# A change to a kernel

A Trainium2 kernel in raw Bass for eight cores. Each change is traced through the code before it is run; then its result is given, and at the end why.

## The inputs

From the reference program:

~~~python
D_MODEL = 1024
BATCH = 1
SEQ = 512
DEPTH = 2
N_A_LAYERS = DEPTH // 2
CONV_WIDTH = 3
PATTERNS = ((128, 1), (512, 4), (2048, 16))
N_GROUPS = len(PATTERNS)
H_G = 8
HEAD_DIM = 64
D_FF = 4 * D_MODEL
EPS = 1e-5
ALIBI_MAX_BIAS = 8.0
NEG_INF = -1e30
kernel_name = 'yoco_shortconv_dilated_attn_trunk'
_drawn_inputs = setup_inputs
def setup_inputs(seed: int = 0) -> dict:
    key = jax.random.key(seed)
    ks = jax.random.split(key, 14)
    n_a = N_A_LAYERS
    n_b = DEPTH - N_A_LAYERS
    qw = N_GROUPS * H_G * HEAD_DIM
    f32 = jnp.float32
    nrm = lambda k, shape: jax.random.normal(k, shape, f32)
    return {
        'x': nrm(ks[0], (BATCH, SEQ, D_MODEL)),
        'norm_mix': 1.0 + 0.05 * nrm(ks[1], (DEPTH, D_MODEL)),
        'norm_mlp': 1.0 + 0.05 * nrm(ks[2], (DEPTH, D_MODEL)),
        'w_a_in': nrm(ks[3], (n_a, D_MODEL, 3 * D_MODEL)) * D_MODEL ** -0.5,
        'conv_w': nrm(ks[4], (n_a, CONV_WIDTH, D_MODEL)) * CONV_WIDTH ** -0.5,
        'w_a_out': nrm(ks[5], (n_a, D_MODEL, D_MODEL)) * D_MODEL ** -0.5,
        'norm_kv': 1.0 + 0.05 * nrm(ks[6], (D_MODEL,)),
        'w_kv': nrm(ks[7], (D_MODEL, 2 * qw)) * D_MODEL ** -0.5,
        'w_q': nrm(ks[8], (n_b, D_MODEL, qw)) * D_MODEL ** -0.5,
        'w_o': nrm(ks[9], (n_b, H_G * HEAD_DIM, D_MODEL)) * (H_G * HEAD_DIM) ** -0.5,
        'w_up': nrm(ks[10], (DEPTH, D_MODEL, D_FF)) * D_MODEL ** -0.5,
        'w_down': nrm(ks[11], (DEPTH, D_FF, D_MODEL)) * (0.5 * D_FF ** -0.5),
        'norm_final': 1.0 + 0.05 * nrm(ks[12], (D_MODEL,)),
    }
def setup_inputs(seed=0):
    import zlib
    import numpy as np
    out = dict(_drawn_inputs(seed))
    spreads = {}
    factors = {'norm_kv': 4.213}
    for name, (base, spread) in spreads.items():
        noise = np.random.default_rng([zlib.crc32(name.encode()), seed]).standard_normal(out[name].shape)
        drawn = base * np.exp(spread * noise) if base else spread * noise
        out[name] = __import__('jax').numpy.asarray(drawn.astype(out[name].dtype))
    for name, factor in factors.items():
        out[name] = (out[name] * factor).astype(out[name].dtype)
    return out
~~~

## The kernel

This version passes the check below. Parts that the changes do not touch are left out, as marked.

~~~python
from contextlib import ExitStack
import concourse.bass as bass
from concourse import mybir
F32 = mybir.dt.float32
F32R = mybir.dt.float32r
ALU = mybir.AluOpType
ACT = mybir.ActivationFunctionType
AX = mybir.AxisListType
P = 128
SEQ = 512
D = 1024
KC = D // P
FF = 4 * D
FC = FF // P
N_GROUPS, H_G, HEAD = 3, 8, 64
# ... lines 16 to 18 left out
CLASSES = 4
# ... lines 20 to 22 left out
WINDOW, FAR, HALO = 256, 64, 2
MAIN = WINDOW + FAR
LAGGED = FAR - 1
COLS = MAIN + 2 * LAGGED + HALO
LAGS = HALO + MAIN
STRIP = WINDOW // CLASSES
PITCH = (COLS + 15) // 16 * 16
ZONE = 2 * STRIP
# ... lines 31 to 37 left out
PANEL = KC * P
RAW_RING = 12
LOOK = 4
HI_RING = LOOK + 2
HALF = PANEL // 2
IN0 = 0
OUT0 = IN0 + 3 * KC
UP0 = OUT0 + KC
DOWN0 = UP0 + FC
TILE_PANELS = KC // 2
# ... lines 48 to 56 left out
DOWN1 = UP1 + UP1_TILES * TILE_PANELS
N_PANELS = DOWN1 + FC
H_PLACES, XQ_PLACES = KC * COLS // PANEL, 2 * KC * ZONE // PANEL
# ... lines 60 to 67 left out
BANKS = 4
U_IN = 0
U_OUT = U_IN + 3 * KC
U_UP0 = U_OUT + KC
U_DOWN0 = U_UP0 + FC
U_Q = U_DOWN0 + KC
U_K = U_Q + N_GROUPS
U_V = U_K + N_K
# ... lines 76 to 84 stand in the diff
EPSC = SLOPES + H_G
SHARED = EPSC + 1
N_CONST = SHARED + HALO
STAT_WIDTHS = (COLS, MAIN)
STAT_TILES = (0, P, NEAR0, NEAR0 + P, Q0)
# ... lines 90 to 92 left out
ALL, TOP, BOTTOM = slice(0, P), slice(0, STRIP), slice(STRIP, P)
V_GROUPS = (1, 2, 0)
# ... lines 95 to 102 stand in the diff
def turn_at(t):
    pair, rest = divmod(t - FIRST_SCORES, PAIR_EVERY)
# ... lines 105 to 109 left out
        place = free.pop(0)
# ... lines 111 to 114 left out
class Steps:
    def __init__(self):
        self.n = 0
# ... lines 118 to 124 stand in the diff
        ctx.enter_context(nc.sbuf_tensor("slab", [P, (nc.sbuf_usable_end - base - 128) // 4], F32))
        end = nc.sbuf_usable_end - 64
        def place(name, shape, dt, offset):
            size = 4
            for n in shape:
                size *= n
            after = offset + (size + 31) // 32 * 32
            assert after <= end, (name, after - end)
            return nc.alloc_sbuf_tensor_at(name, [P, *shape], dtype=dt, offset=offset), after
        h, at = place("h", [KC, COLS], F32, base)
        x_area = at
        h_raw, after_h = place("h_raw", [H_PLACES, PANEL], F32, base)
        h_lo, after_h = place("h_lo", [H_PLACES, PANEL], F32R, base)
        assert after_h <= at
        xn_hi_rows, at = place("xn_hi", [KC, PITCH], F32R, at)
# ... lines 140 to 151 stand in the diff
        sq_sum, at = place("sq_sum", [COLS], F32, at)
        sq, at = place("sq", [COLS], F32, at)
        tmp, at = place("tmp", [2, MAIN], F32, at)
        tmp2, at = place("tmp2", [COLS], F32, at)
        cst, at = place("cst", [N_CONST], F32, at)
        ones, at = place("ones", [P], F32, at)
        idn, at = place("idn", [P], F32, at)
        ms, at = place("ms", [STAT_COLS], F32, at)
        roots, at = place("roots", [STAT_COLS], F32, at)
        ms1, at = place("ms1", [1], F32, at)
        root1, at = place("root1", [1], F32, at)
        rstd1_sq, at = place("rstd1_sq", [1], F32, at)
        ss1, at = place("ss1", [3], F32, at)
        ss_final, at = place("ss_final", [2], F32, at)
        ms_first, at = place("ms_first", [1], F32, at)
        ss_head, at = place("ss_head", [H_G], F32, at)
        rec, at = place("rec", [H_G], F32, at)
# ... lines 169 to 176 stand in the diff
        mixed, at = place("mixed", [MAIN], F32, at)
        assert at <= z_end
        xkv, at = place("xkv", [KC, 2, MAIN], F32R, x_area)
        xkv_hi, xkv_lo = (xkv[:, :, n, :] for n in range(2))
        xq_area = at
        xq_hi, at = place("xq_hi", [KC, ZONE], F32R, at)
        xq_lo, at = place("xq_lo", [KC, ZONE], F32R, at)
        xq_raw, _ = place("xq_raw", [XQ_PLACES, PANEL], F32, xq_area)
        xq_w_lo, after_xq = place("xq_w_lo", [XQ_PLACES, PANEL], F32R, xq_area)
        assert max(at, after_xq) <= x_end
        k_t, at = place("k_t", [PAIRS, SCORES], F32, z_area)
        q_tok, at = place("q_tok", [2, WIDTH], F32, at)
        q_t, at = place("q_t", [PAIRS, N_GROUPS, ZONE], F32, at)
        prob, at = place("prob", [P_RING, SCORES], F32, at)
        prob_t, at = place("prob_t", [H_G, SCORES], F32, at)
        v_sb, at = place("v_sb", [BLOCKS, WIDTH], F32, at)
        o_hi, at = place("o_hi", [PAIRS, ZONE], F32R, at)
        o_lo, at = place("o_lo", [PAIRS, ZONE], F32R, at)
        dist_area = at
        far_dist, at = place("far_dist", [SCORES], F32, at)
        h_q, at = place("h_q", [KC, ZONE], F32, at)
        strip_area = at
        third_strip, at = place("third_strip", [KC, 2, STRIP], F32R, at)
        strip_part, at = place("strip_part", [WIDTH], F32, at)
        key_part, at = place("key_part", [2, FAR_KEYS], F32, at)
        assert at <= z_end
        xn1_hi, at = place("xn1_hi", [KC, ZONE], F32R, x_area)
        xn1_lo, at = place("xn1_lo", [KC, ZONE], F32R, at)
        assert at <= xq_area
        z1_hi, at = place("z1_hi", [FC, ZONE], F32R, z_area)
        z1_lo, at = place("z1_lo", [FC, ZONE], F32R, at)
        relu1, at = place("relu1", [2, HALF], F32, at)
        zz, at = place("zz", [2, HALF], F32, at)
        h2, at = place("h2", [D], F32, at)
        h2_gained, at = place("h2_gained", [D], F32, at)
        h2_sq, at = place("h2_sq", [D], F32, at)
        final, at = place("final", [D], F32, at)
        assert at <= dist_area
        h1_t, at = place("h1_t", [D], F32, dist_area)
        assert at <= strip_area
        gfin, at = place("gfin", [D], F32, strip_area)
        assert at <= z_end
        score_banks = ctx.enter_context(nc.psum_tensor("score_banks", [P, 2 * HALF], F32))
        turn_banks = ctx.enter_context(nc.psum_tensor("turn_banks", [P, 2 * HALF], F32))
        banks = [ctx.enter_context(nc.psum_tensor(f"bank{n}", [P, HALF], F32)) for n in range(BANKS)]
# ... lines 222 to 231 stand in the diff
        hi_done, lo_done, panel_done = sem("hi_done"), sem("lo_done"), sem("panel_done")
        act_freed, dve_freed = sem("act_freed"), sem("dve_freed")
        xhi_done, xn_ready = sem("xhi_done"), sem("xn_ready")
        zhi_done, z_ready = sem("zhi_done"), sem("z_ready")
        xkvhi_done, xkv_ready, xqhi_done, xq_ready = (sem(n) for n in ("xkvhi_done", "xkv_ready", "xqhi_done",
                                                                       "xq_ready"))
        mixed_ready, h_ready = sem("mixed_ready"), sem("h_ready")
        sq_step, sq_ready = sem("sq_step"), sem("sq_ready")
        x_squared = sem("x_squared")
        ss_done, std_done, inv_ready, inv_spread = (sem(n) for n in ("ss_done", "std_done", "inv_ready", "inv_spread"))
        rstd_taken = sem("rstd_taken")
        dve_step = sem("dve_step")
# ... lines 244 to 254 left out
        zz_ready, zt_done, z1hi_done, z1_ready = sem("zz_ready"), sem("zt_done"), sem("z1hi_done"), sem("z1_ready")
        down_half = sem("down_half")
        h2_ready, h2_squared, msf_ready, stdf_done = (sem(n) for n in ("h2_ready", "h2_squared", "msf_ready",
                                                                       "stdf_done"))
        h2g_ready, invf_ready = sem("h2g_ready"), sem("invf_ready")
        out_ready, out_done = sem("out_ready"), sem("out_done")
        def freed(u):
            by_act = [(U_UP0, U_DOWN0), (U_PV - 2, U_PV), (U_UP1, U_DOWN1)]
            count = sum(max(0, min(u + 1, end) - begin) for begin, end in by_act)
            if any(begin <= u < end for begin, end in by_act):
                return act_freed, count
# ... lines 266 to 279 stand in the diff
                        for n in range(count)]
        lo_by_place = [ap[:, n, :] for ap, count in ((w_lo, RAW_RING), (h_lo, H_PLACES), (xq_w_lo, XQ_PLACES))
                       for n in range(count)]
        def panel_raw(p):
            return raw_by_place[places[p][0]]
        def panel_lo(p):
# ... lines 286 to 292 stand in the diff
            return BOTTOM if rows == TOP else TOP
        def other_tile(first):
            return STAT_TILES.index(P + Q0 - first)
# ... lines 296 to 301 left out
        def by_lag(ap):
            return ap.rearrange("p (n i) -> p n i", n=HALO)
# ... lines 304 to 307 left out
        def _(sp):
            def load(p):
                place, before, _ = places[p]
                if p == H_PLACES_FROM:
                    sp.wait_ge(hq_ready, KC)
                if p == XQ_PLACES_FROM:
# ... lines 314 to 330 stand in the diff
                load(p)
                if p == DOWN0 + RAW_RING:
                    sp.dma_start(idn[:, :], ident).then_inc(idn_ready, 16)
                if p == Q_P0 + RAW_RING:
                    sp.dma_start(far_dist[:, :], dist).then_inc(dist_ready, 16)
            sp.wait_ge(panel_done, UP1 + 1)
            sp.dma_start(gfin[:, :], gain_final).then_inc(gfin_ready, 16)
            for n, cols in enumerate(OUT_PIECES):
                sp.wait_ge(out_ready, n + 1)
                sp.dma_start(out_q[:, cols], final[:, cols]).then_inc(out_done, 16)
            sp.wait_ge(out_done, 16 * len(OUT_PIECES))
        @block.tensor
        def _(pe):
# ... lines 344 to 361 left out
            def sums_of_squares(n):
                pe.wait_ge(sq_ready, n + 1)
                if n:
                    pe.wait_ge(rstd_taken, n)
                pe.matmul(stat[:, 0:STAT_WIDTHS[n]], ones[:, :], sq_sum[:, 0:STAT_WIDTHS[n]], start=True,
                          stop=True).then_inc(ss_done, 1)
            def sorted_sums_of_squares():
                pe.wait_ge(sq_ready, 3)
                pe.wait_ge(rstd_taken, 2)
                for col, t in enumerate(STAT_TILES):
                    mm = pe.matmul(stat[:, col:col + 1], sq[:, t:t + P], ones[:, 0:1], start=col == 0,
                                   stop=col == STAT_COLS - 1, skip_group_check=True)
                mm.then_inc(ss_done, 1)
            def spread():
                pe.wait_ge(inv_ready, 1)
                for col in SPREAD_TILES:
                    t = STAT_TILES[col]
                    mm = pe.matmul(stat[:, t:t + P], roots[:, col:col + 1].broadcast_to([P, P]), idn[:, :],
                                   start=True, stop=True)
                mm.then_inc(inv_spread, 1)
            pe.wait_ge(ones_ready, 1)
# ... lines 383 to 425 stand in the diff
                              ready0=KC).then_inc(panel_done, 1)
                if n == 1:
                    sums_of_squares(1)
            for j in range(KC):
                u = U_DOWN0 + j
# ... lines 431 to 437 stand in the diff
                                  ready0=KC).then_inc(panel_done, 1)
            def turn_queries(g):
# ... lines 440 to 442 left out
                for pair in range(PAIRS):
                    cols = slice(pair * P, (pair + 1) * P)
                    mm = pe.transpose(turn_banks[:, cols], q_tok[:, g % 2, cols], idn[:, :])
                mm.then_inc(q_turned, 1)
            pe.wait_ge(idn_ready, 16)
# ... lines 448 to 454 stand in the diff
                    k = 2 * q + c
                    if g == 0:
                        pe.wait_ge(xq_ready, k + 1)
                    mm = tokens_still(p, bank(u)[:, :], xq_hi[:, k, :], xq_lo[:, k, :], halves[c], first=k == 0,
                                      last=k == KC - 1)
                mm.then_inc(panel_done, 1)
# ... lines 461 to 481 left out
            def turn_probs(n):
# ... lines 483 to 486 left out
                for b in range(BLOCKS):
                    mm = pe.transpose(turn_banks[:, b * P:(b + 1) * P], prob[:, n % P_RING, b * P:(b + 1) * P],
                                      idn[:, :])
                mm.then_inc(t_done, 1)
            def attention_steps(t):
                if turn_at(t) is not None:
                    turn_probs(turn_at(t))
                if scores_at(t) is not None:
                    scores(scores_at(t))
# ... lines 496 to 502 stand in the diff
                                  hi_ready=xkvhi_done if t == 0 else None,
                                  ready=xkv_ready if t == 0 else None).then_inc(panel_done, 1)
                else:
                    both = bank(u)[:, 0:2 * keys].rearrange("p (a b) -> p a b", a=2)
                    for k in range(KC):
# ... lines 508 to 510 left out
                        mm = pe.matmul(bank(u)[:, 0:keys], panel_lo(p)[:, w], xkv_hi[:, k, 0:keys], start=False,
                                       stop=k == KC - 1, skip_group_check=True)
                    mm.then_inc(panel_done, 1)
                if t == 1:
                    turn_queries(N_GROUPS - 1)
# ... lines 516 to 522 stand in the diff
                        pe.wait_ge(*freed(u - BANKS))
                    if (g, part) in V_STRIPS:
                        if q == 0:
                            pe.wait_ge(strip_ready, 2)
                        for c in range(2):
# ... lines 528 to 530 left out
                            mm = pe.matmul(bank(u)[:, :], both, panel_lo(p)[:, halves[c]], start=False,
                                           stop=k == KC - 1)
                        continue
                    for c in range(2):
                        k = 2 * q + c
                        mm = tokens_still(p, bank(u)[:, :], xkv_hi[:, k, tokens], xkv_lo[:, k, tokens], halves[c],
                                          first=k == 0, last=k == KC - 1)
# ... lines 538 to 545 left out
            def attend(pair):
                u = U_PV + pair
                pe.wait_ge(*freed(u - BANKS))
                if pair == 0:
                    pe.wait_ge(*freed(U_PV - 1))
                    pe.wait_ge(*freed(U_PV - 3))
                pe.wait_ge(t_used, 2 * pair + 2)
                for b in range(BLOCKS):
                    for e in range(2):
                        n = 2 * pair + e
                        mm = pe.matmul(bank(u)[e * HEAD:(e + 1) * HEAD, 0:ZONE], v_sb[:, b, n * HEAD:(n + 1) * HEAD],
                                       prob_t[:, n, b * P:(b + 1) * P], start=b == 0, stop=b == BLOCKS - 1)
                mm.then_inc(pv_done, 1)
# ... lines 559 to 565 stand in the diff
                    if last and part == 0:
                        mm.then_inc(wo_half, 1)
                mm.then_inc(panel_done, 1)
# ... lines 569 to 577 left out
            for j in range(KC):
                if j % (KC // 2) == 0:
                    pe.wait_ge(h1a_ready if j == 0 else h1b_ready, 1)
                mm = pe.transpose(turn_banks[:, j * P:(j + 1) * P], h1_t[:, j * P:(j + 1) * P], idn[:, :])
                if j % (KC // 2) == KC // 2 - 1:
                    mm.then_inc(h1_turned, 1)
            def turn_z(n):
# ... lines 585 to 589 left out
                for i in range(HALF // P):
                    c = n % 2 * HALF + i * P
                    mm = pe.transpose(turn_banks[:, c:c + P], zz[:, n % 2, i * P:(i + 1) * P], idn[:, :])
                mm.then_inc(zt_done, 1)
            for n in range(UP1_TILES):
                u = U_UP1 + n
# ... lines 596 to 602 stand in the diff
                            pe.wait_ge(xn1_ready, k + 1)
                        mm = tokens_still(p, bank(u)[:, :], xn1_hi[:, k, :], xn1_lo[:, k, :], halves[c], first=k == 0,
                                          last=k == KC - 1)
                    mm.then_inc(panel_done, 1)
                if n:
                    turn_z(n - 1)
# ... lines 609 to 615 stand in the diff
            for k in range(FC - SPLIT_END):
                down(k, 0)
                down(k, 1).then_inc(panel_done, 1)
                if k == TILE_PANELS - 1:
                    turn_z(UP1_TILES - 1)
            for k in range(FC - SPLIT_END, FC):
                mm = down(k, 0)
            mm.then_inc(down_half, 1)
            for k in range(FC - SPLIT_END, FC):
                down(k, 1).then_inc(panel_done, 1)
        @block.scalar
        def _(act):
# ... lines 628 to 634 stand in the diff
                return act.activation(out, in_, ACT.Copy, scale=cst[:, gain + j:gain + j + 1])
            def root(n, to, width):
                act.wait_ge(ss_done, n + 1)
                act.activation(to[:, 0:width], stat[:, 0:width], ACT.Sqrt, scale=1.0 / D,
# ... lines 639 to 666 stand in the diff
                    act.copy(z_hi[:, j, :], mixed[:, :]).then_inc(zhi_done, 1)
            for j in range(KC):
                act.wait_ge(*freed(U_OUT + j))
                gained(xn_hi[:, j, 0:MAIN], h[:, j, 0:MAIN], GMLP0, j).then_inc(xhi_done, 1)
                hi_part(OUT0 + j + LOOK)
            for n in range(FC):
                p, u = UP0 + n, U_UP0 + n
                act.wait_ge(panel_done, p + 1)
# ... lines 675 to 789 left out
            for part in range(2):
                cols = slice(part * HALF, (part + 1) * HALF)
                act.wait_ge(h2_ready, part + 1)
                act.activation(h2_sq[:, cols], h2[:, cols], ACT.Square,
                               accum_out=ss_final[:, part:part + 1]).then_inc(h2_squared, 1)
# ... lines 795 to 799 left out
        def _(dve):
            steps = Steps()
            def step(ins):
                ins.then_inc(dve_step, steps.add())
# ... lines 804 to 810 stand in the diff
                return dve.scalar_tensor_tensor(out=lo, in0=in_, scalar=cst[:, gain + j:gain + j + 1],
                                                in1=hi.bitcast(F32), op0=ALU.mult, op1=ALU.subtract)
            def inverse_roots(root, mean, sums, offset=EPS, apart=False):
                dve.tensor_scalar(mean, sums, 1.0 / D, offset, ALU.mult, ALU.add).then_inc(dve_step, steps.add())
# ... lines 815 to 820 left out
                ins = dve.tensor_scalar(mean, mean, -0.5, 1.5, ALU.mult, ALU.add)
# ... lines 822 to 824 left out
                return dve.tensor_tensor(root, root, mean, ALU.mult)
            def inverse_rms(n):
                cols = slice(0, STAT_WIDTHS[n])
                dve.wait_ge(std_done, n + 1)
# ... lines 829 to 890 stand in the diff
                                      cst[:, SHARED:SHARED + HALO], ALU.mult).then_inc(dve_step, steps.add())
                    step(dve.tensor_scalar(conv[:, 0, :], cu[:, HALO:HALO + MAIN], tap[0], None, ALU.mult))
                    for lag in (1, 2):
                        far = LAGS + (HALO - lag) * FAR
                        dve.scalar_tensor_tensor(out=conv[:, lag, 0:WINDOW], in0=cu[:, HALO - lag:HALO - lag + WINDOW],
                                                 scalar=tap[lag], in1=conv[:, lag - 1, 0:WINDOW], op0=ALU.mult,
                                                 op1=ALU.add).then_inc(dve_step, steps.add())
                        step(dve.scalar_tensor_tensor(out=conv[:, lag, WINDOW:], in0=cu[:, far:far + FAR],
# ... lines 899 to 906 stand in the diff
                    dve.tensor_tensor(mixed[:, :], conv[:, 2, :], gate[:, :], ALU.mult).then_inc(mixed_ready, 1)
                    dve.wait_ge(mixed_ready, j + 1)
# ... lines 909 to 916 stand in the diff
                dve.tensor_tensor(h[:, j, 0:MAIN], h[:, j, 0:MAIN], bank(u)[:, 0:MAIN],
                                  ALU.add).then_inc(dve_freed, 1)
                dve.wait_ge(*freed(u))
                dve.wait_ge(xhi_done, KC + j + 1)
                gained_lo(xn_lo[:, j, 0:MAIN], h[:, j, 0:MAIN], GMLP0, j, xn_hi[:, j, 0:MAIN]).then_inc(xn_ready, 1)
                lo_part(OUT0 + j + LOOK)
            for n in range(FC):
                p, u = UP0 + n, U_UP0 + n
                dve.wait_ge(*freed(u))
# ... lines 926 to 1101 left out
        def _(pool):
# ... lines 1103 to 1131 left out
            for n, part in enumerate((xkv_hi, xkv_lo)):
                pool.tensor_copy(third_strip[:, :, n, :], part[:, :, P:P + STRIP].bitcast(F32)).then_inc(strip_ready, 1)
# ... lines 1134 to 1136 left out
            for part in range(2):
                cols = slice(part * HALF, (part + 1) * HALF)
                pool.wait_ge(h2_ready, part + 1)
                pool.tensor_tensor(h2_gained[:, cols], h2[:, cols], gfin[:, cols], ALU.mult).then_inc(h2g_ready, 1)
# ... lines 1141 to 1147 stand in the diff
    lag_2, lag_1 = ([t - lag for t in far] for lag in (2, 1))
    shared = [0.0, 0.0]
    for n, t in enumerate((lag_2[0], lag_1[0])):
# ... lines 1151 to 1162 left out
        half = by_class[:FAR // 2]
        return P + a, [a + i for i in half] + [a + 1 + i for i in half], (2 * P, 3 * P), (a, a + 1)
    return a, [-1] * (FAR - a) + list(range(a)), (0, WINDOW), (a, a + 1)
def kernel(x, norm_mix, norm_mlp, w_a_in, conv_w, w_a_out, norm_kv, w_kv, w_q, w_o, w_up, w_down, norm_final):
# ... lines 1167 to 1171 left out
        np.asarray(a) for a in (x, norm_mix, norm_mlp, w_a_in, conv_w, w_a_out, norm_kv, w_kv, w_q, w_o,
                                w_up, w_down, norm_final))
    def blocks(w, row, col, rows=D, width=P):
        return w[row:row + rows, col:col + width].reshape(rows // P, P, width).transpose(1, 0, 2)
    panels = []
# ... lines 1177 to 1184 left out
    for pair in range(PAIRS):
        for g in range(N_GROUPS):
            panels.append(blocks(w_kv, 0, g * 2 * WIDTH + pair * P))
    for g in V_GROUPS:
        panels += [blocks(w_kv, 2 * q * P, (2 * g + 1) * WIDTH, 2 * P, HALF) for q in range(TILE_PANELS)]
    panels += [w_o[0][pair * P:(pair + 1) * P] for pair in range(PAIRS)]
# ... lines 1191 to 1199 stand in the diff
        consts[:, n * KC:(n + 1) * KC] = gain.reshape(KC, P).T
    consts[:, SLOPES:SLOPES + H_G] = [-(2.0 ** -(n + 1)) for n in range(H_G)]
    consts[:, EPSC] = EPS
    gain_final = np.ascontiguousarray(np.broadcast_to(norm_final, (P, D)))
    in_maps = []
    for core in range(N_CORES):
        start, far, _, _ = core_tokens(core)
        window = list(range(start, start + WINDOW))
# ... lines 1208 to 1217 stand in the diff
        far_keys = keys[:FAR_KEYS]
        table = []
        for g, seen_by in ((1, far_keys), (2, far_keys[P:] + far_keys[:P]),
                           (0, keys[NEAR0:NEAR0 + NEAR_KEYS])):
            key = np.array(seen_by)[None, :]
            far_by = queries - key
# ... lines 1224 to 1230 stand in the diff
    build(nc, in_maps[0])
    r = run_bass_kernel_spmd(nc, in_maps, core_ids=list(range(N_CORES)))
    out = np.zeros((1, SEQ, D), f)
    for core in range(N_CORES):
        start, _, (begin, end), classes = core_tokens(core)
        for strip, c in enumerate(classes):
            tokens = slice(begin + c, end, CLASSES)
            first = strip * STRIP + (begin + c - start - strip) // CLASSES
            out[0, tokens] = r.results[core]["out_q"][first:first + (end - begin) // CLASSES]
    return out
~~~

## The check

Each version is built for the chip and then run in the instruction-level simulator with its race detector on. The run must end, and the outputs must be finite and agree with the reference within bounds. A version can fail by a data race, a semaphore race, a deadlock, NaN or inf, wrong values, a read of memory that it has not written, or a refusal by the build. The simulator fills memory that was never written with NaN and refuses most reads of bytes that still belong to an earlier tile.

## Change 1, to the kernel above

~~~diff
--- before.py
+++ after.py
@@ -76,9 +76,10 @@
 U_PV = U_V + 2 * N_GROUPS
 U_UP1 = U_PV + PAIRS
 U_DOWN1 = U_UP1 + UP1_TILES
-EARLY, FIRST_BANKS = 4, 6
+EARLY, FIRST_BANKS = 6, 7
+PIECES = (0, 1, 3, 5, 7, KC)
 WARM_UP = 12
-AHEAD = EARLY + HI_RING
+AHEAD, LEAD, LEADS = EARLY + 3, 4, LOOK + 1
 MIX0, GMLP0, GKV, MIX1, GMLP1 = (n * KC for n in range(5))
 TAPS = 5 * KC
 SLOPES = TAPS + 3 * KC
@@ -95,8 +96,14 @@
 V_TILES = (((0, ALL, 0), (P, TOP, 1)), ((Q0, BOTTOM, 1), (0, ALL, 2)), ((NEAR0, ALL, 3), (NEAR0 + P, ALL, 4)))
 V_STRIPS = ((0, 1), (1, 0))
 P_RING = 4
+SUMS_AT = KC - 3
 SQUARES_AT, SPREAD_AT = 3, 8
 FIRST_SCORES, PAIR_EVERY, TURN_AFTER = N_GROUPS, 5, 3
+def part_after(n):
+    if n < LEAD:
+        return AHEAD + n
+    p = n + LEADS
+    return p if AHEAD + LEAD <= p < OUT0 + LOOK else None
 def scores_at(t):
     pair, rest = divmod(t - FIRST_SCORES, PAIR_EVERY)
     return pair if rest == 0 and 0 <= pair < PAIRS else None
@@ -118,7 +125,7 @@
     def add(self):
         self.n += 1
         return 1
-def yoco_core(nc, x_t, weights, consts, dist, gain_final, ident, out_q):
+def yoco_core(nc, x_t, first, weights, consts, dist, gain_final, ident, out_q):
     ctx = ExitStack()
     with ctx:
         base = (nc.sbuf_base + 63) // 64 * 64
@@ -140,12 +147,16 @@
         xn_lo_rows, x_end = place("xn_lo", [KC, PITCH], F32R, at)
         xn_hi, xn_lo = (rows[:, :, 0:COLS] for rows in (xn_hi_rows, xn_lo_rows))
         z_area = x_end
+        x_sq, at = place("x_sq", [KC, COLS], F32, z_area)
+        early_hi, early_end = place("early_hi", [KC, EARLY * P], F32R, at)
         z_hi, at = place("z_hi", [FC, MAIN], F32R, z_area)
+        assert early_end <= at
         z_lo_area = at
         z_lo, z_end = place("z_lo", [FC, MAIN], F32R, at)
         ring_area = z_end
         w_raw, _ = place("w_raw", [RAW_RING, PANEL], F32, ring_area)
         w_lo, at = place("w_lo", [RAW_RING, PANEL], F32R, ring_area)
+        early_raw, early_lo = (ap[:, 0:EARLY, :].rearrange("p a b -> p (a b)") for ap in (w_raw, w_lo))
         w_hi, at = place("w_hi", [HI_RING, PANEL], F32R, at)
         rstd, at = place("rstd", [COLS], F32, at)
         rstd2, at = place("rstd2", [COLS], F32, at)
@@ -169,8 +180,6 @@
         mx, at = place("mx", [H_G], F32, at)
         negm, at = place("negm", [H_G], F32, at)
         scratch = z_lo_area + KC * MAIN * 4
-        x_sq, after_sq = place("x_sq", [KC, COLS], F32, z_area + KC * MAIN * 4)
-        assert after_sq <= z_lo_area
         cu, at = place("cu", [LAGS + HALO * FAR], F32, scratch)
         conv, at = place("conv", [3, MAIN], F32, at)
         gate, at = place("gate", [MAIN], F32, at)
@@ -222,10 +231,10 @@
         stat = turn_banks[:, HALF:]
         def sem(name):
             return ctx.enter_context(nc.semaphore(name))
-        half_ready = [sem(f"half_ready{n}") for n in range(EARLY)]
-        half_hi, half_lo = sem("half_hi"), sem("half_lo")
+        early_ready = [sem(f"early_ready{n}") for n in range(len(PIECES) - 1)]
+        early_hi_done, early_lo_done = sem("early_hi_done"), sem("early_lo_done")
         raw_ready = [sem(f"raw_ready{n}") for n in range(PLACES)]
-        x_ready = [sem(f"x_ready{n}") for n in range(KC)]
+        x_ready = [sem(f"x_ready{n}") for n in range(len(PIECES) - 1)]
         cst_ready, idn_ready, dist_ready, gfin_ready = (sem(n) for n in ("cst_ready", "idn_ready", "dist_ready",
                                                                          "gfin_ready"))
         ones_ready = sem("ones_ready")
@@ -266,14 +275,15 @@
             return dve_freed, u + 1 - count
         def bank(u):
             n = u % FIRST_BANKS
-            if u < U_OUT and n < 2:
-                return score_banks[:, n * HALF:(n + 1) * HALF]
+            if u < U_OUT and n in (0, 1, FIRST_BANKS - 1):
+                return (score_banks if n < 2 else turn_banks)[:, n % 2 * HALF:(n % 2 + 1) * HALF]
             return banks[(n if u < U_OUT else u) % BANKS]
         def held(u):
             if u < U_OUT:
                 return u - FIRST_BANKS
             if u < U_OUT + BANKS:
-                return max(t for t in range(U_OUT) if t % FIRST_BANKS >= 2 and t % FIRST_BANKS % BANKS == u % BANKS)
+                return max(t for t in range(U_OUT) if 2 <= t % FIRST_BANKS < FIRST_BANKS - 1
+                           and t % FIRST_BANKS % BANKS == u % BANKS)
             return u - BANKS
         places = panel_places()
         raw_by_place = [ap[:, n, :] for ap, count in ((w_raw, RAW_RING), (h_raw, H_PLACES), (xq_raw, XQ_PLACES))
@@ -286,7 +296,11 @@
             return lo_by_place[places[p][0]]
         def landed(p):
             place, _, uses = places[p]
-            return raw_ready[place], 16 * uses
+            return raw_ready[place], 16 * (uses - (place < EARLY))
+        def parts(p):
+            return p + 1 - EARLY
+        def piece(k):
+            return next(n for n, end in enumerate(PIECES[1:]) if k < end)
         def hi_slot(p):
             return p % HI_RING
         def other_half(rows):
@@ -314,17 +328,13 @@
                     sp.wait_ge(panel_done, K_P0)
                 if before is not None:
                     sp.wait_ge(panel_done, before + 1)
-                sp.dma_start(panel_raw(p), weights[p]).then_inc(raw_ready[place], 16)
-            def load_x(chunks):
-                for k in chunks:
-                    sp.dma_start(h[:, k, :], x_t[k]).then_inc(x_ready[k], 16)
-            def load_half(p, half, ready):
-                cols = slice(half * HALF, (half + 1) * HALF)
-                sp.dma_start(panel_raw(p)[:, cols], weights[p][:, cols]).then_inc(ready[p], 16)
+                sp.dma_start(panel_raw(p), weights[p - EARLY]).then_inc(raw_ready[place], 16)
             sp.dma_start(cst[:, :], consts).then_inc(cst_ready, 16)
-            for k in range(KC):
-                load_x([k])
-                load_half(k // 2, k % 2, raw_ready if k % 2 else half_ready)
+            for n, (begin, end) in enumerate(zip(PIECES, PIECES[1:])):
+                chunks = h[:, begin:end, :].rearrange("p a b -> p (a b)")
+                sp.dma_start(chunks, x_t[:, begin * COLS:end * COLS]).then_inc(x_ready[n], 16)
+                cols = slice(begin * EARLY * P, end * EARLY * P)
+                sp.dma_start(early_raw[:, cols], first[:, cols]).then_inc(early_ready[n], 16)
             for p in range(EARLY, RAW_RING):
                 load(p)
             for p in range(RAW_RING, N_PANELS):
@@ -383,43 +393,42 @@
             for n in range(WARM_UP):
                 pe.matmul(stat[:, 0:P], ones[:, :], ones[:, :], start=True, stop=True)
             def early(k, n):
-                col = k % 2 * HALF + n * P
-                return k // 2, slice(col, col + P), MAIN if n % 3 == 2 else COLS
+                return slice(n * P, (n + 1) * P), bank(U_IN + n)[:, 0:MAIN if n % 3 == 2 else COLS]
             for k in range(KC):
-                pe.wait_ge(hi_done if k % 2 else half_hi, k // 2 + 1)
+                pe.wait_ge(early_hi_done, k + 1)
                 pe.wait_ge(xhi_done, k + 1)
                 for n in range(EARLY):
-                    p, w, width = early(k, n)
-                    pe.matmul(bank(U_IN + n)[:, 0:width], w_hi[:, p, w], xn_hi[:, k, 0:width], start=k == 0, stop=False)
+                    w, out = early(k, n)
+                    pe.matmul(out, early_hi[:, k, w], xn_hi[:, k, 0:out.shape[1]], start=k == 0, stop=False)
                 pe.wait_ge(xn_ready, k + 1)
                 for n in range(EARLY):
-                    p, w, width = early(k, n)
-                    pe.matmul(bank(U_IN + n)[:, 0:width], w_hi[:, p, w], xn_lo[:, k, 0:width], start=False, stop=False)
-                pe.wait_ge(lo_done if k % 2 else half_lo, k // 2 + 1)
+                    w, out = early(k, n)
+                    pe.matmul(out, early_hi[:, k, w], xn_lo[:, k, 0:out.shape[1]], start=False, stop=False)
+                pe.wait_ge(early_lo_done, k + 1)
                 for n in range(EARLY):
-                    p, w, width = early(k, n)
-                    mm = pe.matmul(bank(U_IN + n)[:, 0:width], panel_lo(p)[:, w], xn_hi[:, k, 0:width], start=False,
-                                   stop=k == KC - 1)
+                    w, out = early(k, n)
+                    w = slice(k * EARLY * P + w.start, k * EARLY * P + w.stop)
+                    mm = pe.matmul(out, early_lo[:, w], xn_hi[:, k, 0:out.shape[1]], start=False, stop=k == KC - 1)
                     if k == KC - 1:
                         mm.then_inc(panel_done, 1)
+                if k == SUMS_AT:
+                    sums_of_squares(0)
             for n in range(EARLY, 3 * KC):
                 p, u, width = IN0 + n, U_IN + n, MAIN if n % 3 == 2 else COLS
-                pe.wait_ge(lo_done, p + 1)
+                pe.wait_ge(lo_done, parts(p))
                 if held(u) >= 0:
                     pe.wait_ge(*freed(held(u)))
                 weights_still(p, bank(u)[:, 0:width], xn_hi, xn_lo, range(KC), slice(0, width)).then_inc(panel_done, 1)
-                if n == EARLY:
-                    sums_of_squares(0)
             for j in range(KC):
                 p, u = OUT0 + j, U_OUT + j
-                pe.wait_ge(lo_done, p + 1)
+                pe.wait_ge(lo_done, parts(p))
                 pe.wait_ge(*freed(held(u)))
                 weights_still(p, bank(u)[:, 0:MAIN], z_hi, z_lo, range(KC), slice(0, MAIN),
                               hi_ready=zhi_done if j == 0 else None,
                               ready=z_ready if j == 0 else None).then_inc(panel_done, 1)
             for n in range(FC):
                 p, u = UP0 + n, U_UP0 + n
-                pe.wait_ge(lo_done, p + 1)
+                pe.wait_ge(lo_done, parts(p))
                 pe.wait_ge(*freed(u - BANKS))
                 weights_still(p, bank(u)[:, 0:MAIN], xn_hi, xn_lo, range(KC), slice(0, MAIN),
                               hi_ready=xhi_done if n == 0 else None, ready=xn_ready if n == 0 else None,
@@ -431,7 +440,7 @@
                 pe.wait_ge(*freed(u - BANKS))
                 for q in range(FC // KC):
                     p = DOWN0 + j * (FC // KC) + q
-                    pe.wait_ge(lo_done, p + 1)
+                    pe.wait_ge(lo_done, parts(p))
                     weights_still(p, bank(u)[:, 0:MAIN], z_hi, z_lo, range(q * KC, (q + 1) * KC), slice(0, MAIN),
                                   first=q == 0, last=q == FC // KC - 1, hi_ready=zhi_done if j == 0 else None,
                                   ready=z_ready if j == 0 else None,
@@ -448,7 +457,7 @@
             for t in range(N_Q):
                 p, (g, q) = Q_P0 + t, divmod(t, TILE_PANELS)
                 u = U_Q + g
-                pe.wait_ge(lo_done, p + 1)
+                pe.wait_ge(lo_done, parts(p))
                 if q == 0:
                     pe.wait_ge(*freed(u - BANKS))
                 for c in range(2):
@@ -496,7 +505,7 @@
             for t in range(N_K):
                 p, u, g = K_P0 + t, U_K + t, t % N_GROUPS
                 first, keys = (NEAR0, NEAR_KEYS) if g == 0 else (0, FAR_KEYS)
-                pe.wait_ge(lo_done, p + 1)
+                pe.wait_ge(lo_done, parts(p))
                 pe.wait_ge(*freed(u - BANKS))
                 if g == 0:
                     weights_still(p, bank(u)[:, 0:keys], xkv_hi, xkv_lo, range(KC), slice(first, first + keys),
@@ -516,7 +525,7 @@
                 attention_steps(t)
             for t in range(N_V):
                 p, (g, q) = V_P0 + t, divmod(t, TILE_PANELS)
-                pe.wait_ge(lo_done, p + 1)
+                pe.wait_ge(lo_done, parts(p))
                 for part, (first, _, _) in enumerate(V_TILES[g]):
                     u, tokens = U_V + 2 * g + part, slice(first, first + P)
                     if q == 0:
@@ -559,7 +568,7 @@
             def project(pair):
                 p, last = WO0 + pair, pair == PAIRS - 1
                 pe.wait_ge(o_ready, pair + 1)
-                pe.wait_ge(lo_done, p + 1)
+                pe.wait_ge(lo_done, parts(p))
                 for part in range(2):
                     mm = tokens_still(p, score_banks[:, halves[part]], o_hi[:, pair, :], o_lo[:, pair, :], halves[part],
                                       first=False, last=last, skip_group_check=True)
@@ -596,7 +605,7 @@
                 pe.wait_ge(*freed(u - BANKS))
                 for q in range(TILE_PANELS):
                     p = UP1 + n * TILE_PANELS + q
-                    pe.wait_ge(lo_done, p + 1)
+                    pe.wait_ge(lo_done, parts(p))
                     for c in range(2):
                         k = 2 * q + c
                         if n == 0:
@@ -609,7 +618,7 @@
             for part in range(2):
                 pe.wait_ge(*freed(U_DOWN1 + part - BANKS))
             def down(k, part):
-                pe.wait_ge(lo_done, DOWN1 + k + 1)
+                pe.wait_ge(lo_done, parts(DOWN1 + k))
                 pe.wait_ge(z1_ready, k // (HALF // P) + 1)
                 return tokens_still(DOWN1 + k, bank(U_DOWN1 + part)[:, :], z1_hi[:, k, :], z1_lo[:, k, :], halves[part],
                                     first=k == 0, last=k == FC - 1)
@@ -628,7 +637,7 @@
             def hi_part(p):
                 if p < N_PANELS:
                     act.wait_ge(*landed(p))
-                    if p >= HI_RING:
+                    if p >= EARLY + HI_RING:
                         act.wait_ge(panel_done, p - HI_RING + 1)
                     act.copy(w_hi[:, hi_slot(p), :], panel_raw(p)).then_inc(hi_done, 1)
             def gained(out, in_, gain, j):
@@ -639,28 +648,22 @@
                                bias=cst[:, EPSC:EPSC + 1]).then_inc(std_done, 1)
             act.wait_ge(ones_ready, 1)
             act.activation(roots[:, 0:1], ones[:, 0:1], ACT.Sqrt)
-            def first_hi(p, half, ready, done):
-                cols = slice(half * HALF, (half + 1) * HALF)
-                act.wait_ge(ready[p], 16)
-                act.copy(w_hi[:, p, cols], panel_raw(p)[:, cols]).then_inc(done, 1)
-            def x_hi(chunks):
-                for k in chunks:
-                    act.wait_ge(x_ready[k], 16)
-                    gained(xn_hi[:, k, :], h[:, k, :], MIX0, k).then_inc(xhi_done, 1)
             act.wait_ge(cst_ready, 16)
             for k in range(KC):
-                x_hi([k])
-                if k % 2:
-                    first_hi(k // 2, 1, raw_ready, hi_done)
-                else:
-                    first_hi(k // 2, 0, half_ready, half_hi)
+                if k in PIECES:
+                    act.wait_ge(x_ready[piece(k)], 16)
+                gained(xn_hi[:, k, :], h[:, k, :], MIX0, k).then_inc(xhi_done, 1)
+                if k in PIECES:
+                    act.wait_ge(early_ready[piece(k)], 16)
+                cols = slice(k * EARLY * P, (k + 1) * EARLY * P)
+                act.copy(early_hi[:, k, :], early_raw[:, cols]).then_inc(early_hi_done, 1)
                 act.activation(x_sq[:, k, :], h[:, k, :], ACT.Square).then_inc(x_squared, 1)
             for p in range(EARLY, AHEAD):
                 hi_part(p)
             root(0, rstd, COLS)
             for n in range(3 * KC):
-                if n + LOOK >= AHEAD:
-                    hi_part(IN0 + n + LOOK)
+                if part_after(n) is not None:
+                    hi_part(part_after(n))
                 if n % 3 == 2:
                     j = n // 3
                     act.wait_ge(mixed_ready, j + 1)
@@ -804,7 +807,7 @@
                 dve.wait_ge(dve_step, steps.n)
             def lo_part(p):
                 if p < N_PANELS:
-                    dve.wait_ge(hi_done, p + 1)
+                    dve.wait_ge(hi_done, parts(p))
                     dve.tensor_tensor(panel_lo(p), panel_raw(p), w_hi[:, hi_slot(p), :].bitcast(F32),
                                       ALU.subtract).then_inc(lo_done, 1)
             def gained_lo(lo, in_, gain, j, hi):
@@ -829,62 +832,39 @@
                 step(inverse_roots(rstd[:, cols], rstd2[:, cols], stat[:, cols]))
                 step(dve.tensor_tensor(rstd2[:, cols], rstd[:, cols], rstd[:, cols], ALU.mult))
                 dve.sem_inc(rstd_taken, 1)
-            def evict_gate(u):
-                dve.tensor_tensor(gate[:, :], bank(u)[:, 0:MAIN], rstd[:, 0:MAIN], ALU.mult).then_inc(dve_freed, 1)
-            def first_lo(p, half, hi_ready, done):
-                cols = slice(half * HALF, (half + 1) * HALF)
-                dve.wait_ge(hi_ready, p + 1)
-                dve.tensor_tensor(panel_lo(p)[:, cols], panel_raw(p)[:, cols], w_hi[:, p, cols].bitcast(F32),
-                                  ALU.subtract).then_inc(done, 1)
-            def x_lo(chunks):
-                for k in chunks:
-                    dve.wait_ge(xhi_done, k + 1)
-                    gained_lo(xn_lo[:, k, :], h[:, k, :], MIX0, k, xn_hi[:, k, :]).then_inc(xn_ready, 1)
+            def add_squares(k):
+                dve.wait_ge(x_squared, k + 1)
+                return dve.tensor_tensor(sq_sum[:, :], sq_sum[:, :] if k > 1 else x_sq[:, 0, :], x_sq[:, k, :], ALU.add)
             dve.wait_ge(cst_ready, 16)
             for k in range(KC):
-                x_lo([k])
-                if k % 2:
-                    first_lo(k // 2, 1, hi_done, lo_done)
-                else:
-                    first_lo(k // 2, 0, half_hi, half_lo)
-            lo_part(EARLY)
-            for k in range(1, KC):
-                dve.wait_ge(x_squared, k + 1)
-                ins = dve.tensor_tensor(sq_sum[:, :], sq_sum[:, :] if k > 1 else x_sq[:, 0, :], x_sq[:, k, :], ALU.add)
-                if k < KC - 1:
-                    step(ins)
-            ins.then_inc(sq_ready, 1)
-            lo_part(EARLY + 1)
+                dve.wait_ge(xhi_done, k + 1)
+                gained_lo(xn_lo[:, k, :], h[:, k, :], MIX0, k, xn_hi[:, k, :]).then_inc(xn_ready, 1)
+                cols = slice(k * EARLY * P, (k + 1) * EARLY * P)
+                dve.wait_ge(early_hi_done, k + 1)
+                dve.tensor_tensor(early_lo[:, cols], early_raw[:, cols], early_hi[:, k, :].bitcast(F32),
+                                  ALU.subtract).then_inc(early_lo_done, 1)
+                if k >= 2:
+                    step(add_squares(k - 1))
+            add_squares(KC - 1).then_inc(sq_ready, 1)
+            for p in range(EARLY, AHEAD):
+                lo_part(p)
+            inverse_rms(0)
             for n in range(3 * KC):
                 (j, part), u = divmod(n, 3), U_IN + n
                 tap = [cst[:, TAPS + k * KC + j:TAPS + k * KC + j + 1] for k in range(3)]
                 sums = bank(u)
                 dve.wait_ge(panel_done, IN0 + n + 1)
-                if n == 0:
-                    dve.tensor_copy(tmp2[:, :], sums[:, 0:COLS]).then_inc(dve_freed, 1)
-                    dve.wait_ge(*freed(u))
-                elif part == 0:
+                if part == 0:
                     dve.tensor_tensor(tmp2[:, :], sums[:, 0:COLS], rstd2[:, :], ALU.mult).then_inc(dve_freed, 1)
                     dve.wait_ge(*freed(u))
                 elif part == 1:
-                    times, ready = sums, dve_freed
-                    if j == 0:
-                        dve.tensor_tensor(tmp2[:, :], tmp2[:, :], sums[:, 0:COLS], ALU.mult).then_inc(dve_freed, 1)
-                        for p in range(EARLY + 2, AHEAD):
-                            lo_part(p)
-                        dve.wait_ge(*freed(u))
-                        inverse_rms(0)
-                        dve.wait_ge(panel_done, IN0 + n + 2)
-                        evict_gate(u + 1)
-                        times, ready = rstd2, dve_step
-                        steps.add()
                     body = COLS - HALO
-                    dve.tensor_tensor(cu[:, HALO:LAGS], tmp2[:, 0:MAIN], times[:, 0:MAIN],
+                    dve.tensor_tensor(cu[:, HALO:LAGS], tmp2[:, 0:MAIN], sums[:, 0:MAIN],
                                       ALU.mult).then_inc(dve_step, steps.add())
                     dve.tensor_tensor(by_lag(cu[:, LAGS:])[:, :, 1:], by_lag(tmp2[:, MAIN:body]),
-                                      by_lag(times[:, MAIN:body]), ALU.mult).then_inc(dve_step, steps.add())
-                    dve.tensor_tensor(cu[:, 0:HALO], tmp2[:, body:], times[:, body:COLS],
-                                      ALU.mult).then_inc(ready, 1)
+                                      by_lag(sums[:, MAIN:body]), ALU.mult).then_inc(dve_step, steps.add())
+                    dve.tensor_tensor(cu[:, 0:HALO], tmp2[:, body:], sums[:, body:COLS],
+                                      ALU.mult).then_inc(dve_freed, 1)
                     dve.wait_ge(dve_step, steps.n)
                     dve.wait_ge(*freed(u))
                     dve.tensor_tensor(by_lag(cu[:, LAGS:])[:, :, 0], cu[:, WINDOW:WINDOW + HALO],
@@ -899,8 +879,7 @@
                                                       scalar=tap[lag], in1=conv[:, lag - 1, WINDOW:], op0=ALU.mult,
                                                       op1=ALU.add))
                 else:
-                    if j:
-                        evict_gate(u)
+                    dve.tensor_tensor(gate[:, :], sums[:, 0:MAIN], rstd[:, 0:MAIN], ALU.mult).then_inc(dve_freed, 1)
                     dve.wait_ge(*freed(u))
                     if j:
                         dve.wait_ge(z_ready, j)
@@ -909,8 +888,8 @@
                     dve.wait_ge(zhi_done, j + 1)
                     dve.tensor_tensor(z_lo[:, j, :], mixed[:, :], z_hi[:, j, :].bitcast(F32),
                                       ALU.subtract).then_inc(z_ready, 1)
-                if n + LOOK >= AHEAD:
-                    lo_part(IN0 + n + LOOK)
+                if part_after(n) is not None:
+                    lo_part(part_after(n))
             for j in range(KC):
                 u = U_OUT + j
                 dve.wait_ge(panel_done, OUT0 + j + 1)
@@ -1141,7 +1120,7 @@
 def build(nc, arrays):
     ins = {n: nc.dram_tensor(n, a.shape, F32, kind="ExternalInput").ap() for n, a in arrays.items()}
     out_q = nc.dram_tensor("out_q", (ZONE, D), F32, kind="ExternalOutput").ap()
-    yoco_core(nc, ins["x_t"], ins["weights"], ins["consts"], ins["dist"], ins["gain_final"], ins["ident"], out_q)
+    yoco_core(nc, ins["x_t"], ins["first"], ins["weights"], ins["consts"], ins["dist"], ins["gain_final"], ins["ident"], out_q)
 def core_columns(core):
     start, far, _, _ = core_tokens(core)
     window = list(range(start, start + WINDOW))
@@ -1191,9 +1170,8 @@
     for n in range(UP1_TILES):
         panels += [blocks(w_up[1], 2 * q * P, n * HALF, 2 * P, HALF) for q in range(TILE_PANELS)]
     panels += [w_down[1][k * P:(k + 1) * P] for k in range(FC)]
-    weights = np.stack([p.reshape(P, PANEL) for p in panels])
-    first = weights[:EARLY].reshape(EARLY, P, KC, P).transpose(1, 2, 0, 3)
-    weights[:EARLY] = first.reshape(P, EARLY, PANEL).transpose(1, 0, 2)
+    first = np.stack([p.reshape(P, KC, P) for p in panels[:EARLY]], axis=2).reshape(P, KC * EARLY * P)
+    weights = np.stack([p.reshape(P, PANEL) for p in panels[EARLY:]])
     consts = np.zeros((P, N_CONST), f)
     gains = (norm_mix[0], norm_mlp[0], norm_kv, norm_mix[1], norm_mlp[1])
     for n, gain in enumerate(gains + tuple(conv_w[0])):
@@ -1208,10 +1186,10 @@
         columns, shared = core_columns(core)
         consts = consts.copy()
         consts[:, SHARED:SHARED + HALO] = shared
-        x_t = np.zeros((KC, P, COLS), f)
+        x_t = np.zeros((P, KC, COLS), f)
         for c, t in enumerate(columns):
             if 0 <= t < SEQ:
-                x_t[:, :, c] = x[0, t].reshape(KC, P)
+                x_t[:, :, c] = x[0, t].reshape(KC, P).T
         keys = far + [t for r in range(2) for t in window[r::CLASSES]]
         keys += [t for i in range(2, WINDOW, CLASSES) for t in window[i:i + 2]]
         queries = np.array(keys[Q0:Q0 + ZONE])[:, None]
@@ -1224,7 +1202,7 @@
             seen = (key >= 0) & (far_by >= 0) & (far_by <= P * DILATIONS[g]) & (far_by % DILATIONS[g] == 0)
             table.append(np.where(seen, far_by, MASKED))
         in_maps.append({
-            "x_t": x_t, "weights": weights, "consts": consts, "dist": np.concatenate(table, axis=1).astype(f),
+            "x_t": x_t.reshape(P, KC * COLS), "first": first, "weights": weights, "consts": consts, "dist": np.concatenate(table, axis=1).astype(f),
             "gain_final": gain_final, "ident": np.eye(P, dtype=f),
         })
     nc = bacc.Bacc("TRN2", target_bir_lowering=False, num_devices=1)
~~~

### Trace

1. Hunks in order.
- Constants: EARLY 4→6, FIRST_BANKS 6→7, PIECES (0,1,3,5,7,8), AHEAD = 9, LEAD 4, LEADS 5. New SUMS_AT = 5 and `part_after`.
- `yoco_core` gains the DRAM input `first`.
- SBUF: `x_sq` moves to `z_area`, `early_hi` follows it, and `early_raw`/`early_lo` are flat views of places 0..5. The old `x_sq` placement goes.
- Semaphores: `early_ready` (5), `early_hi_done`, `early_lo_done`, `x_ready` (5).
- `bank`/`held`: `turn_banks[:, 0:HALF]` becomes a seventh bank. `landed`, `parts` and `piece` change or appear.
- SP: piecewise loads, and `weights[p - EARLY]`.
- PE: early loop over 6 units, `sums_of_squares(0)` after k = 5, and every `lo_done` wait through `parts`.
- ACT: `hi_part` threshold 12, new early loop, `part_after`.
- DVE: new early loop, squares interleaved, j = 0 special case removed, `part_after`.
- Host: `first`, shortened `weights`, `x_t` as [P, KC·COLS].

2. Space. COLS = 320 + 126 + 2 = 448. `x_sq` takes 8·448·4 = 14336 bytes, `early_hi` 8·768·4 = 24576, together 38912. `z_hi` takes 32·320·4 = 40960, so `assert early_end <= at` holds. `early_raw` has 6·1024 = 6144 columns, equal to KC·EARLY·P = 8·768. The outer layout does not grow.

3. Host data. `np.stack([... (P, KC, P)], axis=2)` gives (P, KC, 6, P), so chunk k of unit n starts at column k·768 + n·128. PE reads `early_lo` at `k * EARLY * P + w.start`, and `early_hi[:, k, w]` with w = n·128, which match. `x_t[:, :, c] = x[0, t].reshape(KC, P).T` is (P, KC), and the flat slice `begin * COLS:end * COLS` matches the contiguous `h` rows. `weights` starts at panel 6, and `load` uses `p - EARLY`. The later host name `first` in the output loop is assigned after `in_maps` is built. Inside the PE block `first` is a local, while SP reads the parameter.

4. Load waits. `k in PIECES` holds for 0, 1, 3, 5, 7, with `piece` 0, 1, 2, 3, 4. Chunks 2, 4 and 6 are covered by the wait one trip before on ACT. DVE reads `h` after `xhi_done` and `early_raw` after `early_hi_done`, both raised behind those waits. DVE writes `early_lo[k]` over `early_raw[k]`, and the only other reader, the ACT copy of k, has raised `early_hi_done` to k+1. Each DMA piece has its own semaphore, waited at its full 16.

5. Does SP overwrite early weights too soon, now that place 0 mixes panels? `load(12)` waits for `panel_done` of the place's earlier user; `panel_places` is partly left out. If place i belongs first to panel i, the load of place 0 needs `panel_done` 1. That is raised by the k = 7, n = 0 matmul. The matmuls still to come read columns 5376..6143, all in place 5 (5120..6143). Place 4 ends at 5119, holding chunks up to k = 6. The Trainium skill's page "TensorE: Matmul & The Clock Gate" states that matmuls start and complete in program order, so all reads of places 0..4 are finished. Place 5 needs `panel_done` 6, raised by the last early matmul. DVE's reads came before the PE's `early_lo_done` wait. Closed.

6. Semaphore values. Places 0..5 no longer raise `raw_ready` on their first use; `16 * (uses - (place < EARLY))` gives 16 for a second use. Places 6..11 keep 16 for the first. `hi_done` and `lo_done` now start at panel 6: `parts(6)` = 1, `parts(12)` = 7. ACT emits 6, 7, 8; then n = 0..3 give 9..12; n = 4..7 give none; n = 8 gives 13; n = 22 gives 27; n = 23 gives 28, rejected by `p < OUT0 + LOOK` = 28. The output loop starts at `OUT0 + 0 + LOOK` = 28. Each panel appears once, in order, and DVE uses the same list.

7. The w_hi ring. Panels 6..11 fill slots 0..5 for the first time, since the early weights now use `early_hi`. Panel 12 reuses slot 0 after `panel_done` 7, so panel 6 is finished; the PE wait on `lo_done` for panel 6 also puts DVE's read before it. Panel 27 waits for 22, which covers panel 21 in the same slot 3.

8. Can PE stall for ever at k = 5? `sums_of_squares(0)` waits for `sq_ready` 1, raised by `add_squares(7)`. DVE needs `xhi_done`, `early_hi_done` and `x_squared` up to 8; ACT's early loop needs only DMA. Neither waits on PE. ACT then does 6..8, with no `panel_done` wait since p < 12, and `root(0)` gets `ss_done` 1. DVE's `lo_part(6..8)` needs `hi_done` 1..3, and `inverse_rms(0)` needs `std_done` 1. PE resumes k = 6, 7. No cycle.

9. Later cycles. At n = 3 ACT waits for `panel_done` 7; panel 6 needs `lo_done` 1, present before the loop, and `held(6)` = -1. Panel 7 needs unit 0 freed. Panel 13 needs `lo_part(13)` after DVE's n = 8, which needs `panel_done` 9 and `zhi_done` 3. ACT reaches that copy after `hi_part(13)`, needing `panel_done` 8 and the landing of 13, whose load waits for 2 at the place order of step 5. Panel 24 needs n = 19 finished, that is 20 panels. The lead of five leaves slack everywhere.

10. Banks. Units mod 7: 0, 1 score halves; 2, 3, 4, 5 map to banks 2, 3, 0, 1; 6 is the lower turn bank. `stat` is the upper one, `turn_banks[:, HALF:]`, another 2 KiB bank, so ACT and DVE reading `stat` beside panel 6 do not collide. The stat matmul inside the open groups clears bits only in its own bank, by the skill's PSUM page. At the handover `held(24..27)` = 18, 19, 23, 17, the last users of banks 0..3. The wait for `freed(23)` at unit 26 is `dve_freed` 24 and covers unit 20 in the turn bank too.

11. DVE arithmetic. `inverse_rms(0)` precedes n = 0 with both `step` calls, so `rstd` and `rstd2` are complete. Unit 0 gives sums·rstd², unit 1 multiplies by raw sums, and the gate takes rstd, the same product as the removed j = 0 branch. `dve_freed` rises once per unit: part 0, the third `cu` product of part 1, and the gate. That makes 24 against `freed(u)` = u+1. The special `steps.add()` went with its increment. Between squares, `step(add_squares(k - 1))` waits for k = 1..6 before `sq_sum` is read again.

12. Overlay of `z_hi` on `x_sq` and `early_hi`. In the mix stage `z_hi[:, 0..7, :]` covers 10240 bytes, only `x_sq`. ACT writes it after `mixed_ready`, behind every DVE read of the squares. `early_hi` starts at byte 14336, reached by `z_hi` row 11 only in the MLP stage, after ACT waits on `panel_done` of a later panel, so PE has finished it. The scratch from `z_lo_area` onwards lies outside.

13. No fault was found. The riskiest new access is SP's reload of places 0..5, whose contents now belong to chunks, not panels. `sp.wait_ge(panel_done, before + 1)` closes it, given ordered matmul completion. The residual doubt is the left-out part of `panel_places` and of the matmul helpers. The forecast is a pass.

Verdict before the run: it passes the check (chance of passing: 90 in 100).

### Result

The version passed the check.

## Why change 1 passed

A near version read memory that it had not written, or went out of bounds:

~~~text
RuntimeError: Attempt to read data for sbuf tensor h_49 (id: 7) accessed memory that's potentially conflicting with
  - h_row_50 (line 140, 
~~~

From that version to this one:

~~~diff
--- before.py
+++ after.py
@@ -140,5 +140,4 @@
             return nc.alloc_sbuf_tensor_at(name, [P, *shape], dtype=dt, offset=offset), after
         h, at = place("h", [KC, COLS], F32, base)
-        h_row, _ = place("h_row", [KC * COLS], F32, base)
         x_area = at
         h_raw, after_h = place("h_raw", [H_PLACES, PANEL], F32, base)
@@ -157,7 +156,6 @@
         ring_area = z_end
         w_raw, _ = place("w_raw", [RAW_RING, PANEL], F32, ring_area)
-        early_raw, _ = place("early_raw", [KC * EARLY * P], F32, ring_area)
-        early_lo, _ = place("early_lo", [KC, EARLY * P], F32R, ring_area)
         w_lo, at = place("w_lo", [RAW_RING, PANEL], F32R, ring_area)
+        early_raw, early_lo = (ap[:, 0:EARLY, :].rearrange("p a b -> p (a b)") for ap in (w_raw, w_lo))
         w_hi, at = place("w_hi", [HI_RING, PANEL], F32R, at)
         rstd, at = place("rstd", [COLS], F32, at)
@@ -334,6 +332,6 @@
             sp.dma_start(cst[:, :], consts).then_inc(cst_ready, 16)
             for n, (begin, end) in enumerate(zip(PIECES, PIECES[1:])):
-                cols = slice(begin * COLS, end * COLS)
-                sp.dma_start(h_row[:, cols], x_t[:, cols]).then_inc(x_ready[n], 16)
+                chunks = h[:, begin:end, :].rearrange("p a b -> p (a b)")
+                sp.dma_start(chunks, x_t[:, begin * COLS:end * COLS]).then_inc(x_ready[n], 16)
                 cols = slice(begin * EARLY * P, end * EARLY * P)
                 sp.dma_start(early_raw[:, cols], first[:, cols]).then_inc(early_ready[n], 16)
@@ -410,5 +408,6 @@
                 for n in range(EARLY):
                     w, out = early(k, n)
-                    mm = pe.matmul(out, early_lo[:, k, w], xn_hi[:, k, 0:out.shape[1]], start=False, stop=k == KC - 1)
+                    w = slice(k * EARLY * P + w.start, k * EARLY * P + w.stop)
+                    mm = pe.matmul(out, early_lo[:, w], xn_hi[:, k, 0:out.shape[1]], start=False, stop=k == KC - 1)
                     if k == KC - 1:
                         mm.then_inc(panel_done, 1)
@@ -843,5 +842,5 @@
                 cols = slice(k * EARLY * P, (k + 1) * EARLY * P)
                 dve.wait_ge(early_hi_done, k + 1)
-                dve.tensor_tensor(early_lo[:, k, :], early_raw[:, cols], early_hi[:, k, :].bitcast(F32),
+                dve.tensor_tensor(early_lo[:, cols], early_raw[:, cols], early_hi[:, k, :].bitcast(F32),
                                   ALU.subtract).then_inc(early_lo_done, 1)
                 if k >= 2:
~~~

The place most easily broken is the flat, piecewise load of x into bytes later read as `h`. Here `chunks = h[:, begin:end, :].rearrange("p a b -> p (a b)")` makes the DMA destination a view of `h`. ACT waits on `x_ready[piece(k)]` and then reads `h[:, k, :]` under the name that wrote it.

The near version placed a second tensor, `h_row`, at the same `base` and let the DMA write through it. Its message names `h_49` read while conflicting with `h_row_50`. The rule, from the message and the check's text, is that most reads of bytes are refused unless they go through the tensor that last wrote them. The message does not name the instruction; likely it is ACT's first `gained(xn_hi[:, k, :], h[:, k, :], MIX0, k)`.

The near version also placed `early_raw` and `early_lo` as separate tensors at `ring_area`, the offset of `w_raw` and `w_lo`; whether those would have been refused too is not run. Here both are views, `ap[:, 0:EARLY, :]`, of the two ring tensors. DVE writes `early_lo` and PE reads it under one owner, chunk by chunk.

Reuse of the ring places is kept by `sp.wait_ge(panel_done, before + 1)`, and the early weights in `early_hi` leave `w_hi` free for panels 6 to 11.

On a chip. No chip run of this version is shown, and a pass in the simulator leaves that open.

The trace in hindsight. The forecast was right. Steps 5 to 8 and 12 carry it: reload of the places, hi and lo counts, `w_hi` ring, the sums inside the open loop, and the overlay. Step 3 checked that the flat slice matches `h` in layout, but no step asked under which tensor name the bytes are written, the point on which the near version failed.
Step 5 is false in "The matmuls still to come read columns 5376..6143": once n = 0 of k = 7 is done, n = 1..5 read 5504..6143. The conclusion stands, as place 5 covers 5120..6143.
Steps 5 and 9 rested on the left-out `panel_places`; the result settles that doubt for the simulator.

To carry over. When a change flattens a load or regroups tiles over existing SBUF bytes, check that every write and later read goes through a view of one owning tensor; two placements may share an offset, as `w_raw` and `w_lo` do, but the simulator refuses most reads through one of them of bytes that were last written through the other, even where the layout matches.
